# A change to a kernel

A Trainium2 kernel in raw Bass. Each change is traced through the code before it is run; then its result is given, and at the end why.

## The inputs

From the reference program:

~~~python
D_MODEL = 1024
BATCH = 1
SEQ = 128
DEPTH = 2
DEC_BATCH = 1
DEC_SEQ = 256
PAST_LEN = 128
GRID_W = 64
POOL_WIDTH = D_MODEL // 4
POOL_WINDOWS = (2, 4, 8, 16)
POOL_GROUPS = len(POOL_WINDOWS)
POOL_GC = POOL_WIDTH // POOL_GROUPS
ATTN_HEADS = 4
HEAD_DIM = 64
V_DIM = 2 * HEAD_DIM
ATTN_WIDTH = ATTN_HEADS * V_DIM
QK_WIDTH = ATTN_HEADS * 2 * HEAD_DIM
CONV_WIDTH = D_MODEL - POOL_WIDTH - ATTN_WIDTH
CONV_K = 31
MIX_WIDTH = POOL_WIDTH + ATTN_WIDTH + CONV_WIDTH
IN_WIDTH = POOL_WIDTH + 2 * QK_WIDTH + ATTN_WIDTH + 2 * CONV_WIDTH
AXIS_DIM = HEAD_DIM // 2
ROPE_THETA = 10000.0
N_GROUPS = 4
EXPERTS_PER_GROUP = 8
N_EXPERTS = N_GROUPS * EXPERTS_PER_GROUP
TOP_K = 2
EXPERT_FF = D_MODEL // 4
ALPHA = (2 * DEPTH) ** 0.25
BETA = (8 * DEPTH) ** -0.25
LN_EPS = 1e-5
Q_BLOCK = 128
kernel_name = "hybrid_pool_diffattn_conformer_hmoe_step"
~~~

The reference program's inputs, by name, type and shape:

~~~text
x_prompt: float32 [1, 128, 1024]
x_sample: float32 [1, 256, 1024]
cache_k: float32 [1, 2, 128, 4, 2, 64]
cache_v: float32 [1, 2, 128, 4, 128]
c: float32 [1, 1024]
c_ctx: float32 [1024]
w_mod: float32 [2, 1024, 6144]
b_mod: float32 [2, 6144]
w_in: float32 [2, 1024, 2304]
w_out: float32 [2, 1024, 1024]
pool_w: float32 [2, 4, 64, 64]
pool_scale: float32 [2, 256]
diff_lambda: float32 [2, 4, 64]
subln_g: float32 [2, 128]
conv_dw: float32 [2, 31, 256]
conv_ln_g: float32 [2, 256]
conv_ln_b: float32 [2, 256]
conv_pw: float32 [2, 256, 256]
ln1_g: float32 [2, 1024]
ln1_b: float32 [2, 1024]
ln2_g: float32 [2, 1024]
ln2_b: float32 [2, 1024]
router_grp: float32 [2, 1024, 4]
router_grp_b: float32 [2, 4]
router_exp: float32 [2, 1024, 32]
router_exp_b: float32 [2, 32]
w_gate: float32 [2, 32, 1024, 256]
w_up: float32 [2, 32, 1024, 256]
w_down: float32 [2, 32, 256, 1024]
~~~

## The kernel

This version passes the check below. Parts that the changes do not touch are left out, as marked.

~~~python
from contextlib import ExitStack
import math
import numpy as np
import concourse.bass as bass
from concourse import mybir
F32 = mybir.dt.float32
I32 = mybir.dt.int32
ALU = mybir.AluOpType
ACT = mybir.ActivationFunctionType
AX = mybir.AxisListType.X
ds = bass.ds
P = 128
D = 1024
# ... lines 14 to 17 left out
T = SEQ + LAT
NT = T // P
KD = D // P
GRID_W = 64
POOL = D // 4
# ... lines 23 to 27 left out
CONV = D - POOL - AW
TAPS = 31
AXIS = HD // 2
NG = 4
EPG = 8
NE = NG * EPG
FF = D // 4
ALPHA = (2 * DEPTH) ** 0.25
EPS = 1e-5
PAIRS = 2 * T
ST = PAIRS // P
W = 64
RING = 4
SLOT_COLS = 768
HALF = SLOT_COLS // 2
SLOT = KD * SLOT_COLS
NMOD = 6 * KD
MOD_STEPS = 6 * D // (2 * SLOT_COLS)
STEP_TILES = 2 * SLOT_COLS // P
GROUP_TILES = STEP_TILES // 4
USES = (4, 3, 3, 2)
MAIN_ROUNDS = NE // RING
# ... lines 50 to 56 stand in the diff
POOL_COLS = 2 * PP + SEQ + 2 * PP + LAT
POOL_LAT = 3 * PP + SEQ
POOL_N = POOL_COLS - 2 * PP
CP = TAPS // 2
GLU_COLS = 4 * CP + T
GLU_LAT = 3 * CP + SEQ
CONV_N = GLU_COLS - 2 * CP
CONV_LAT = 2 * CP + SEQ
VECS = [("b_mod", NMOD), ("pool_scale", POOL // P), ("subln_g", 1), ("conv_ln_g", CONV // P),
        ("conv_ln_b", CONV // P), ("ln1_g", KD), ("ln1_b", KD), ("ln2_g", KD), ("ln2_b", KD)]
VCOL, NVEC = {}, 0
for _name, _n in VECS:
    VCOL[_name] = NVEC
    NVEC += _n
CONST_COLS = [("ident", P), ("ones", P), ("rot", P), ("cos", LAT), ("sin", LAT),
              ("rank", NE), ("turns", MAX_TURNS), ("inv", 2 * POOL_N), ("tri", P), ("place", P),
              ("chunk", CHUNKS), ("sixty_fours", STEPS_64), ("tok", 2 * NT), ("tok_rank", 2 * NT), ("row", 1)]
def shape_constants():
    c = {}
    c["ident"] = np.eye(P)
# ... lines 77 to 79 left out
    half = AXIS // 2
    for j in range(P):
        if (j // half) % 2 == 0:
            rot[j + half, j] = -1.0
        else:
            rot[j - half, j] = 1.0
# ... lines 86 to 90 left out
    ang = coord[(p // AXIS) % 2, :] * inv[p % half][:, None]
# ... lines 92 to 95 left out
    c["chunk"] = np.tile(np.arange(CHUNKS), (P, 1))
# ... lines 97 to 109 left out
    table = np.concatenate([c[n].reshape(P, k) for n, k in CONST_COLS], axis=1).astype(np.float32)
    lam = np.array([0.8 - 0.6 * math.exp(-0.3 * l) for l in range(DEPTH)])
    lam = np.stack([lam, 1.0 - lam], axis=-1)[:, None, :].repeat(P, axis=1).astype(np.float32)
    return table, lam
class Signal:
    def __init__(self, sem, per_layer, step=1, credit=0):
        self.sem, self.per_layer, self.step, self.credit = sem, per_layer, step, credit
    def at(self, l, n):
        return (l * self.per_layer + n) * self.step + self.credit
class Steps:
# ... lines 120 to 125 left out
    def check(self):
        assert self.n == self.raised.per_layer, (self.raised.sem, self.n, self.raised.per_layer)
DVE_STEPS = 191
def build(nc, g, consts, lam_dram, u_rows, y_pairs, y_prompt, y_sample, new_k, new_v):
    with ExitStack() as ctx:
        def sb(name, shape, dt=F32):
            return ctx.enter_context(nc.sbuf_tensor(name, shape, dt))
        def signal(name, per_layer, step=1, credit=0):
            return Signal(ctx.enter_context(nc.semaphore(name)), per_layer, step, credit)
        ring = sb("ring", [P, RING, SLOT])
# ... lines 136 to 138 left out
        XS = 6912
        arena = sb("arena", [P, 2 * XS])
        pool_sums = sb("pool_sums", [P, 4 * POOL_COLS])
# ... lines 142 to 158 left out
        extra_tab = sb("extra_tab", [1, LISTED], I32)
        turns_tab = sb("turns_tab", [1, DEPTH], I32)
        row_idx = sb("row_idx", [P, 2 * CHUNKS], I32)
        extra_idx = sb("extra_idx", [P, 2, 2], I32)
        C, at = {}, 0
        for name, n in CONST_COLS:
            C[name] = cst[:, at:at + n]
            at += n
        ident = C["ident"]
        def place(base, *sizes):
            out, at = [], base
            for n in sizes:
                out.append(arena[:, at:at + n])
                at += n
            return out, at
        (mixT, qT, kT, ckT), end = place(0, KD * T, HEADS * T, HEADS * T, HEADS * PAST)
        assert end <= XS
        (vrow, cv, ck_rows, apad, glu, cacc, probs, dw_rows), end = place(
            XS, NT * AW, AW, QK, 2 * POOL_COLS, 2 * GLU_COLS, 2 * CONV_N, 4 * T, CONV)
        assert end <= 2 * XS
# ... lines 179 to 186 left out
        csil = arena[:, XS + NT * AW + AW + QK + 2 * POOL_COLS:][:, 0:2 * T].rearrange("p (c n) -> p c n", c=2)
# ... lines 188 to 190 left out
        uflat = uT[:].rearrange("p m t -> p (m t)")
        aT = uflat[:, 0:2 * T].rearrange("p (b k q) -> p b k q", b=2, k=NT)
        orow = uflat[:, 2 * T:2 * T + NT * AW].rearrange("p (t h e) -> p t h e", t=NT, h=HEADS)
        crow = uflat[:, 2 * T + NT * AW:2 * T + NT * AW + NT * CONV].rearrange("p (t n) -> p t n", t=NT)
        sumX = pool_sums[:, 0:2 * POOL_COLS].rearrange("p (c n) -> p c n", c=2)
        sumY = pool_sums[:, 2 * POOL_COLS:4 * POOL_COLS].rearrange("p (c n) -> p c n", c=2)
        mrow = arena[:, 0:2 * HALF].rearrange("p (b n) -> p b n", b=2)
        yk = arena[:, 0:NT * 2 * D].rearrange("p (t n) -> p t n", t=NT)
        urow = arena[:, XS:XS + NT * D].rearrange("p (t n) -> p t n", t=NT)
        ysum = urow
        hot = arena[:, XS + NT * D:XS + NT * D + 2 * NT * P].rearrange("p (i n) -> p i n", i=2 * NT)
        at_ = XS + NT * D + 2 * NT * P
        codes = arena[:, at_:at_ + 4 * NT * CHUNKS].rearrange("p (i n) -> p i n", i=2 * NT)
        at_ += 4 * NT * CHUNKS
# ... lines 205 to 211 stand in the diff
        hrow = arena[:, NT * 2 * D + FF:NT * 2 * D + 2 * FF].rearrange("p (b n) -> p b n", b=2)
        assert NT * 2 * D + 2 * FF <= XS and 2 * W == P and FF == 2 * P
        hT = krow[:, 0:FF].rearrange("p (b n) -> p b n", b=2)
        tri = C["tri"]
        ln_t = arena[:, XS + NT * AW:XS + NT * AW + (2 + KD) * T].rearrange("p (b n) -> p b n", b=2 + KD)
        xrow = arena[:, 0:NT * D].rearrange("p (t n) -> p t n", t=NT)
        at = [0]
        def rts(*shape):
            n = int(np.prod(shape))
            v = arena[:, at[0]:at[0] + n]
            at[0] += n
            return v if len(shape) == 1 else v.rearrange("p (a b) -> p a b", a=shape[0])
        lg = rts(NT, NG + NE)
        og = rts(NT, NG)
        gtmp = rts(NT, NG)
        o12 = rts(2 * NT, NE)
        o1, o2 = o12[:, 0:NT], o12[:, NT:]
        etmp, asg = rts(NT, NE), rts(NT, NE)
        prod = rts(2 * NT, NE)
        over = rts(NE, STEPS_64)
        over6 = rts(2 * NT, STEPS_64)
        ce, cb = rts(NE), rts(NE + 1)
        code_big = rts(2 * CHUNKS)
        upto = rts(LISTED, NE)
        r3 = sb("r3", [P, 12, NT])
        gmax, gsum, gw, m1, m2, cm, q, w1, w2, rq, gcm, _ = [r3[:, i, :] for i in range(12)]
        r6 = sb("r6", [P, 6, 2 * NT])
        c12, e12, r12, j12, p12, b12 = [r6[:, i, :] for i in range(6)]
# ... lines 240 to 246 stand in the diff
        bstat = sb("bstat", [P, NT, 6])
        cstat = sb("cstat", [P, NT, 4])
        rms = sb("rms", [P, 2, NT * HEADS])
        ps = ctx.enter_context(nc.psum_tensor("ps", [P, 8, 512], F32))
        s_cst = signal("const_loaded", 0, 16)
        s_xin = signal("x_rows_loaded", 0, 16)
        s_cin = signal("cond_loaded", 0, 16)
        s_xt = signal("x_turned", 0)
        s_ctl = signal("tables_zeroed", 0)
        s_crow = signal("cond_rows_silu", 0)
        s_cT = signal("cond_transposed", 0)
        s_sT = signal("cond_ready", 0)
        s_zero = signal("zeros_written", 0)
        vec_loaded = signal("vec_loaded", len(VECS) + 2, 16)
        vec_ready = signal("vec_transposed", 1, credit=1)
# ... lines 262 to 265 left out
        lam_ready = signal("lambda_ready", 1, credit=1)
# ... lines 267 to 271 left out
        slot_done = [signal(f"slot_done{s}", USES[s], credit=1) for s in range(RING)]
        slot_loaded = [signal(f"slot_loaded{s}", USES[s], 32) for s in range(RING)]
        glu_cols_loaded = signal("glu_columns_loaded", 1, 16)
        exp_loaded = [signal(f"expert_loaded{s}", 0, 16) for s in range(RING)]
# ... lines 276 to 329 left out
        x_mid_dve = signal("x_mid_dve", KD // 2)
        u2_act = signal("u2_act", KD // 2)
        u2_dve = signal("u2_dve", KD // 2)
        logits_ready = signal("logits_ready", 1)
        urow_turned = signal("urow_turned", 6)
        urow_ready = signal("urow_ready", 6)
        gdiff = signal("group_diff", 1)
        gexp = signal("group_exp", 1)
        ediff = signal("expert_diff", 1)
        eexp = signal("expert_exp", 1)
        assign_ready = signal("assignment", 1)
        ranks_ready = signal("ranks", 1)
        codes_ready = signal("chunk_codes", 1)
        code_sums = signal("code_sums", 1)
# ... lines 344 to 351 stand in the diff
        h_ready = signal("h_rows_ready", 0, credit=2)
        h_turned = signal("h_turned", 0, credit=2)
        hT_ready = signal("h_columns_ready", 0, credit=2)
# ... lines 355 to 361 stand in the diff
        out_k = signal("new_kv_stored", 2, 16)
        kv_free = signal("kv_rows_free", 1, credit=1)
        out_turned = signal("out_turned", 0)
        out_rows = signal("out_rows", 0)
        s_out = signal("y_stored", 0, 16)
        dve_self = signal("dve_step", DVE_STEPS)
        def engine_wait(eng):
            def wait(sig, l, n, alone=False):
                eng.wait_ge(sig.sem, sig.at(l, n))
                if alone:
                    eng.nop(nofuse=True)
            return wait
        def rounds_before(eng, l):
            turns = eng.value_load(turns_tab[0:1, 0:1], min_val=1, max_val=MAX_TURNS) if l else 0
            full = l * MAIN_ROUNDS
# ... lines 377 to 381 left out
        slot = [ring[:, s, :].rearrange("p (k n) -> p k n", k=KD) for s in range(RING)]
        gate_w = [ring[:, s, 0:KD * FF].rearrange("p (k f) -> p k f", k=KD) for s in range(RING)]
        up_w = [ring[:, s, KD * FF:2 * KD * FF].rearrange("p (k f) -> p k f", k=KD) for s in range(RING)]
        gate_up_w = [ring[:, s, 0:2 * KD * FF].rearrange("p (j k f) -> p j k f", j=2, k=KD) for s in range(RING)]
        down_w = [ring[:, s, 2 * KD * FF:3 * KD * FF].rearrange("p (k n) -> p k n", k=2) for s in range(RING)]
# ... lines 387 to 397 left out
        def _(sp):
# ... lines 399 to 402 left out
            for l in range(DEPTH):
                before, turns_before, slot_before = rounds_before(sp, l)
                def load_slot(s, use, parts, first=None):
                    sp.wait_ge(slot_done[s].sem, slot_before(s) + l * USES[s] + (use + 1))
                    sp.nop(nofuse=True)
                    for i, (dst, src) in enumerate(parts):
                        sp.dma_start(dst, src).then_inc((first if first and i == 0 else slot_loaded[s]).sem, 16)
# ... lines 410 to 420 left out
                load_slot(0, 1, [(slot[0][:, :, POOL:SLOT_COLS], cols(w_in, c0, c0 + 2 * CONV, 0, KD)),
                                 (slot[0][:, 0:h2, 0:POOL], cols(w_in, 0, POOL, 0, h2)),
                                 (slot[0][:, h2:KD, 0:POOL], cols(w_in, 0, POOL, h2, KD))], first=glu_cols_loaded)
# ... lines 424 to 432 left out
                sp.dma_start(tail_w, cols(w_out, SLOT_COLS, D, 0, KD)).then_inc(tail_loaded.sem, 16)
                load_mod(2)
                load_mod(3)
                def load_experts(n, expert, used):
                    for i in range(n):
                        e = expert(i)
                        sp.wait_ge(slot_done[i].sem, used(i) + l * USES[i] + (USES[i] + 1))
                        sp.nop(nofuse=True)
                        sp.dma_start(gate_w[i], g["w_gate"][l:l + 1, ds(e, 1)].rearrange(
                            "o a (p k) f -> p (o a k) f", k=KD)).then_inc(exp_loaded[i].sem, 16)
                        sp.dma_start(up_w[i], g["w_up"][l:l + 1, ds(e, 1)].rearrange(
                            "o a (p k) f -> p (o a k) f", k=KD)).then_inc(exp_loaded[i].sem, 16)
                        sp.dma_start(down_w[i], g["w_down"][l:l + 1, ds(e, 1)].rearrange(
                            "o a (k p) n -> p (o a k) n", p=P)).then_inc(exp_loaded[i].sem, 16)
                with sp.Fori(0, MAIN_ROUNDS) as r:
                    load_experts(RING, lambda i: r * RING + i, lambda i: slot_before(i) + r)
                wait(chunks_ready, l, 1, alone=True)
                turns = turns_now(sp, l)
                with sp.Fori(0, turns) as r:
                    load_experts(2, lambda i: sp.value_load(extra_tab[0:1, ds(r * 2 + i, 1)], min_val=0, max_val=NE - 1),
                                 lambda i: slot_before(i) + MAIN_ROUNDS + r)
        @block.gpsimd
# ... lines 455 to 467 stand in the diff
                wait(vec_ready, l, 0, alone=True)
                for name, n in VECS:
                    pool.dma_start(vec_rows[VCOL[name]:VCOL[name] + n, :], row(name, n)).then_inc(vec_loaded.sem, 16)
                wait(lam_ready, l, 0, alone=True)
                pool.dma_start(lam_in[:], g["diff_lambda"][l:l + 1]).then_inc(vec_loaded.sem, 16)
                pool.dma_start(lam_c[:], lam_dram[l:l + 1].rearrange("o p c -> (o p) c")).then_inc(vec_loaded.sem, 16)
                wait(layer_x, l, KD, alone=True)
                pool.dma_start(dw_rows[0:TAPS, :], g["conv_dw"][l:l + 1].rearrange("o k n -> (o k) n")).then_inc(taps_loaded.sem, 16)
                pool.dma_start(ck_rows, g["cache_k"][0, l:l + 1].rearrange("o t h m d -> (o t) (h m d)")).then_inc(mix_loaded.sem, 16)
                pool.dma_start(cv, g["cache_v"][0, l:l + 1].rearrange("o t h e -> (o t) (h e)")).then_inc(mix_loaded.sem, 16)
                pool.dma_start(conv_pw[:], g["conv_pw"][l:l + 1].rearrange("o (k p) n -> p (o k) n", p=P)).then_inc(mix_loaded.sem, 16)
                for b in range(4):
                    q = 64 * (b % 2)
                    pool.dma_start(pool_blk[q:q + 64, b // 2, q:q + 64], g["pool_w"][l:l + 1, b].rearrange(
                        "o c d -> (o c) d")).then_inc(mix_loaded.sem, 16)
                pool.dma_start(router_w[:, :, 0:NG], g["router_grp"][l:l + 1].rearrange(
                    "o (k p) n -> p (o k) n", p=P)).then_inc(rt_loaded.sem, 16)
                pool.dma_start(router_w[:, :, NG:], g["router_exp"][l:l + 1].rearrange(
                    "o (k p) n -> p (o k) n", p=P)).then_inc(rt_loaded.sem, 16)
                pool.dma_start(router_b[0:NG, :], g["router_grp_b"][l:l + 1].rearrange("o n -> n o")).then_inc(rt_loaded.sem, 16)
                pool.dma_start(router_b[NG:, :], g["router_exp_b"][l:l + 1].rearrange("o n -> n o")).then_inc(rt_loaded.sem, 16)
                wait(ck_copied, l, 2, alone=True)
                pool.dma_start(new_k[0, l:l + 1].rearrange("o t h m d -> (o t) (h m d)"), krow[:]).then_inc(out_k.sem, 16)
                wait(proj_act, l, 13, alone=True)
                pool.dma_start(new_v[0, l:l + 1].rearrange("o t h e -> (o t) (h e)"), vrow[:, 0, :]).then_inc(out_k.sem, 16)
                for t in range(NT):
                    wait(urow_ready, l, 2 * t + 2, alone=True)
                    pool.dma_start(u_rows.rearrange("(t q h) n -> t q (h n)", t=NT, h=2)[t], urow[:, t, :]).then_inc(u_stored.sem, 16)
# ... lines 496 to 541 stand in the diff
                pool.dma_start(dst, xrow[:, t, :]).then_inc(s_out.sem, 16)
            pool.wait_ge(s_out.sem, 16 * NT)
        @block.tensor
        def _(pe):
            wait = engine_wait(pe)
            mm, tr = nc.tensor.matmul, nc.tensor.transpose
            pe.wait_ge(s_cst.sem, 16)
            pe.wait_ge(s_xin.sem, 32)
            for m in range(KD):
                for t in range(NT):
                    last = tr(ps[:, m, t * P:(t + 1) * P], xrow[:, t, m * P:(m + 1) * P], ident)
                last.then_inc(s_xt.sem, 1)
            pe.wait_ge(s_crow.sem, 1)
            pe.wait_ge(layer_x.sem, 1)
            for v in range(2):
                last = tr(ps[:, 0, 8 * v:8 * v + 8], krow[0:8, 256 + v * P:256 + (v + 1) * P], ident[0:8, 0:8])
# ... lines 558 to 561 left out
            for l in range(DEPTH):
                before, turns_before, slot_before = rounds_before(pe, l)
                def vectors():
                    wait(vec_loaded, l, len(VECS) + 2)
                    tr(ps[:, 6, 0:NVEC], vec_rows[:], ident[0:NVEC, 0:NVEC]).then_inc(vec_ready.sem, 1)
                def mod_product(j, bank, ks):
                    sa, sb_ = MOD_SLOTS[j]
                    if ks[0] == 0:
                        for s, use in zip(MOD_SLOTS[j], MOD_USE[j]):
                            pe.wait_ge(slot_loaded[s].sem, l * (32 * USES[s]) + 32 * (use + 1))
                    for k in ks:
                        both = sT[:, 2 * k:2 * k + 32]
                        for g_ in range(4):
# ... lines 575 to 578 left out
                            if k == KD - 1:
                                last.then_inc((slot_done[s] if g_ % 2 else mod_rows).sem, 1)
                def mod_turn(j, bank):
                    wait(mod_rows_copied, l, j + 1)
                    for i in range(GROUP_TILES):
                        last = tr(ps[:, bank, i * P:(i + 1) * P], mrow[:, j % 2, i * P:(i + 1) * P], ident)
# ... lines 585 to 620 left out
                for c in range(2):
                    last = tr(ps[:, 5, 32 * c:32 * c + TAPS], dw_rows[0:TAPS, c * P:(c + 1) * P], ident[0:TAPS, 0:TAPS])
                last.then_inc(dw_ready.sem, 1)
                pe.wait_ge(slot_loaded[0].sem, l * (32 * USES[0]) + 64)
# ... lines 625 to 627 left out
                project(5, 0, P, sig=slot_done[0])
                pe.wait_ge(slot_loaded[1].sem, l * (32 * USES[1]) + 64)
                for n in range(8):
                    if n == 6:
                        pe.wait_ge(slot_loaded[2].sem, l * (32 * USES[2]) + 64)
                    project(6 + n, 1 + n // 6, (n % 6) * P, sig=slot_done[1] if n == 5 else proj_ready)
                    if n >= 1:
                        rotate(n - 1)
                for t in range(NT):
                    project(14 + t, 2, 2 * P, rows=t, sig=slot_done[2] if t == NT - 1 else proj_ready)
# ... lines 638 to 643 left out
                for h in range(HEADS):
                    last = tr(ps[:, 2, h * P:(h + 1) * P], ck_rows[:, h * P:(h + 1) * P], ident)
                last.then_inc(ck_turned.sem, 1)
                wait(proj_act, l, 14)
                for h in range(HEADS):
                    last = tr(ps[:, 3, h * P:(h + 1) * P], kT[:, h, 0:SEQ], ident)
                last.then_inc(ck_turned.sem, 1)
                wait(conv_done, l, 1)
                for t in range(NT):
# ... lines 653 to 655 left out
                    for c in range(2):
                        last = tr(ps[:, 6 + t // 2, (t % 2) * CONV + c * P:(t % 2) * CONV + (c + 1) * P],
                                  cacc[:, c, a:a + P], ident)
# ... lines 659 to 675 left out
                def turn(u):
# ... lines 677 to 679 left out
                    for k in range(1 if u % NT == 0 else NT):
                        last = tr(ps[:, 4 + u % 2, k * P:(k + 1) * P], probs[:, u % 2, 0, k * P:(k + 1) * P], ident)
# ... lines 682 to 701 left out
                def conv_back():
                    wait(scores_used, l, NU)
                    for c in range(2):
                        for t in range(NT):
                            last = tr(ps[:, 2 + c, t * P:(t + 1) * P], crow[:, t, c * P:(c + 1) * P], ident)
# ... lines 707 to 726 left out
                for h in range(HEADS):
                    wait(o_normed, l, h + 1)
                    for t in range(NT):
                        last = tr(ps[:, (6 + h) % 8, t * P:(t + 1) * P], orow[:, t, h, :], ident)
# ... lines 731 to 746 left out
                pe.wait_ge(slot_loaded[3].sem, l * (32 * USES[3]) + 64)
                wait(tail_loaded, l, 1)
                for m in range(KD):
# ... lines 750 to 756 left out
                    last.then_inc({5: slot_done[3], 7: tail_used}.get(m, y1_ready).sem, 1)
# ... lines 758 to 766 left out
                for t in range(NT):
                    last = tr(ps[:, 5, t * (NG + NE):(t + 1) * (NG + NE)], lgT[:, t * P:(t + 1) * P],
                              ident[0:NG + NE, 0:NG + NE])
                last.then_inc(logits_ready.sem, 1)
                for n in range(6):
                    t, h = n // 2, n % 2
                    if n >= 4:
                        wait(urow_ready, l, n - 3)
                    for m in range(4):
                        last = tr(ps[:, n % 4, m * P:(m + 1) * P], uT[:, 4 * h + m, t * P:(t + 1) * P], ident)
                    last.then_inc(urow_turned.sem, 1)
                wait(assign_ready, l, 1)
                mm(ps[:, 7, 0:NT * NE], tri, asg_flat, start=True, stop=False, skip_group_check=True)
                for n in range(NT, 0, -1):
                    last = mm(ps[:, 7, (NT + 1 - n) * NE:(NT + 1) * NE], C["ones"], asg_flat[:, 0:n * NE], start=False,
                              stop=(n == 1), skip_group_check=True)
                last.then_inc(ranks_ready.sem, 1)
                wait(codes_ready, l, 1)
                for i in range(2 * NT):
                    last = mm(ps[:, 7, 0:2 * CHUNKS], hot[:, i, :], codes[:, i, :], start=(i == 0), stop=(i == 2 * NT - 1))
# ... lines 787 to 797 stand in the diff
                    pe.wait_ge(xc_ready.sem, done + (i + 3))
                    pe.wait_ge(h_ready.sem, done + (i + 1))
                    for k in range(KD):
                        for half in range(2):
                            last = mm(ps[W * half:W * (half + 1), i % 2, 0:2 * P].rearrange("p (j f) -> p j f", j=2),
                                      xc[:, i % 2, k, :], gate_up_w[s][:, :, k, half * P:(half + 1) * P],
                                      start=(k == 0), stop=(k == KD - 1), tile_position=(0, W * half))
                    last.then_inc(gu_ready.sem, 1)
                def turn_h(done, i):
                    pe.wait_ge(h_ready.sem, done + (i + 3))
                    pe.wait_ge(hT_ready.sem, done + (i + 1))
                    tr(ps[:, 2 + 5 * (i % 2), 0:P], hrow[:, i % 2, :], ident).then_inc(h_turned.sem, 1)
                def down(done, i, s):
                    pe.wait_ge(hT_ready.sem, done + (i + 3))
                    pe.wait_ge(y_rows.sem, done + (i + 1))
                    for f in range(2):
                        for half in range(2):
                            last = mm(ps[W * half:W * (half + 1), 3 + i % 2, :], hT[:, i % 2, f * W:(f + 1) * W],
                                      down_w[s][:, f, half * 512:(half + 1) * 512],
# ... lines 817 to 849 stand in the diff
                        wait(z_ready, l, KD + m - 3)
                    for t in range(NT):
                        last = tr(ps[:, m % 4, t * P:(t + 1) * P], ysum[:, t, m * P:(m + 1) * P], ident)
                    last.then_inc(y2_ready.sem, 1)
                    if m >= 1:
                        layer_norm(1, m - 1)
                layer_norm(1, KD - 1)
            wait(layer_x, DEPTH, KD)
            for n in range(2 * NT):
                t, h = n // 2, n % 2
                for m in range(4):
                    last = tr(ps[:, n, m * P:(m + 1) * P], xT[:, 4 * h + m, t * P:(t + 1) * P], ident)
                last.then_inc(out_turned.sem, 1)
        @block.scalar
        def _(act):
# ... lines 865 to 875 left out
            for l in range(DEPTH):
                before, turns_before, slot_before = rounds_before(act, l)
# ... lines 878 to 881 left out
                def mod_rows_out(j, bank):
                    wait(mod_rows, l, 2 * j + 2)
                    for s, use in zip(MOD_SLOTS[j], MOD_USE[j]):
                        act.wait_ge(slot_done[s].sem, slot_before(s) + l * USES[s] + (use + 1 + 1))
# ... lines 886 to 896 left out
                def proj_wait(n):
                    if n == 5:
                        act.wait_ge(slot_done[0].sem, slot_before(0) + l * USES[0] + (2 + 1))
                    elif n == 11:
                        act.wait_ge(slot_done[1].sem, slot_before(1) + l * USES[1] + (2 + 1))
                    elif n == 16:
                        act.wait_ge(slot_done[2].sem, slot_before(2) + l * USES[2] + (2 + 1))
# ... lines 904 to 919 left out
                wait(kv_free, l, 0)
# ... lines 921 to 980 left out
                def squares_root(which):
# ... lines 982 to 985 left out
                    fn(ln_t[:, 1, :], ps[:, 5, 0:T], ACT.Sqrt, bias=epsc[:], scale=1.0 / D).then_inc(root_ready.sem, 1)
# ... lines 987 to 995 left out
                        modulate(m - 2 if i < KD // 2 else m, SH2, SC2, u2_act)
                wait(logits_T, l, 1)
                fn(lgT, ps[0:NG + NE, 6, 0:T], ID, bias=router_b[:]).then_inc(logits_copied.sem, 1)
                wait(gdiff, l, 1)
                fn(gtmp, gtmp, ACT.Exp).then_inc(gexp.sem, 1)
                wait(out_k, l, 2)
                for n in range(6):
                    t, h = n // 2, n % 2
                    wait(urow_turned, l, n + 1)
                    dst = urow[:, t, :].rearrange("q (k p) -> q p k", k=KD)[:, h * 64:(h + 1) * 64, :]
                    fn(dst, ps[:, n % 4, :].rearrange("q (p k) -> q p k", k=KD), ID).then_inc(urow_ready.sem, 1)
                wait(ediff, l, 1)
                fn(q, q, ACT.Exp).then_inc(eexp.sem, 1)
                def silu(done, i):
# ... lines 1010 to 1038 stand in the diff
                    act.dma_start(yk[:, t, :], y_pairs.rearrange("(t q r) n -> t q (r n)", t=NT, r=4)[t]).then_inc(y_loaded[t].sem, 16)
                scale_x()
                squares_root(1)
                for m in range(KD):
                    wait(normed, l, KD + m + 1)
                    fn(xT[:, m, :], uT[:, m, :], ID, bias=vcol("ln2_b", m), scale=vcol("ln2_g", m)).then_inc(layer_x.sem, 1)
            for n in range(2 * NT):
                t, h = n // 2, n % 2
                act.wait_ge(out_turned.sem, n + 1)
                fn(xrow[:, t, 512 * h:512 * h + 512], ps[:, n, :], ID).then_inc(out_rows.sem, 1)
        @block.vector
        def _(dve):
            wait = engine_wait(dve)
            v = nc.vector
# ... lines 1053 to 1055 left out
            for l in range(DEPTH):
                before, turns_before, slot_before = rounds_before(dve, l)
# ... lines 1058 to 1066 left out
                v.memset(arena[:, XS + NT * AW + AW + QK:XS + NT * AW + AW + QK + 2 * (POOL_COLS + GLU_COLS)],
# ... lines 1068 to 1215 left out
                def residual_norm(which):
                    o = which * KD
                    wait(mod_done, l, 2)
                    for m in range(KD):
# ... lines 1220 to 1222 left out
                        elif m == 5:
                            dve.wait_ge(slot_done[3].sem, slot_before(3) + l * USES[3] + (2 + 1))
# ... lines 1225 to 1234 left out
                    for m in range(KD):
                        v.scalar_tensor_tensor(uT[:, m, :], ps[:, 4, 0:T], -1.0 / D, uT[:, m, :], ALU.mult, ALU.add).then_inc(centred.sem, 1)
# ... lines 1237 to 1302 left out
                step(v.tensor_tensor(own_chunk, bn(C["chunk"], SIX, CHUNKS), bl(b12, SIX, CHUNKS), ALU.is_equal))
                own.add(v.tensor_tensor(codes[:, :, 0:CHUNKS], own_chunk, bl(C["tok"], SIX, CHUNKS), ALU.mult))
                v.tensor_tensor(codes[:, :, CHUNKS:], own_chunk, bl(C["tok_rank"], SIX, CHUNKS), ALU.mult).then_inc(codes_ready.sem, 1)
                nextra = cb[0:1, NE:NE + 1]
                own.add(v.tensor_tensor(upto[0:1], cb[0:1, 0:NE].unsqueeze(1).to_broadcast([1, LISTED, NE]),
                                        C["chunk"][0:1, 0:LISTED].unsqueeze(2).to_broadcast([1, LISTED, NE]), ALU.is_le))
                step(v.tensor_scalar(rnd[:, 0:MAX_TURNS], C["turns"][0:1], nextra, None, ALU.is_lt))
                own.add(v.tensor_reduce(extras_f[:], upto[0:1], AX, ALU.add))
                step(v.tensor_reduce(rnd[:, MAX_TURNS:], rnd[:, 0:MAX_TURNS], AX, ALU.add))
                wait(code_sums, l, 1)
                step(v.tensor_scalar(code_big, ps[:, 7, 0:2 * CHUNKS], 0.0, 100000.0, ALU.is_equal, ALU.mult))
                step(v.scalar_tensor_tensor(code_big, ps[:, 7, 0:2 * CHUNKS], 2.0, code_big, ALU.mult, ALU.add))
                v.tensor_scalar(row_idx[:], code_big, C["row"], None, ALU.add).then_inc(idx_ready.sem, 1)
                own.add(v.tensor_scalar(extra_tab[:], extras_f[:], -1.0, None, ALU.add))
                v.tensor_scalar(turns_tab[:, l:l + 1], rnd[:, MAX_TURNS:], 1.0, None, ALU.max).then_inc(chunks_ready.sem, 1)
                wait(gexp, l, 1)
                step(v.tensor_reduce(gsum, gtmp, AX, ALU.add))
                step(v.reciprocal(gw, gsum))
                wait(eexp, l, 1)
                step(v.tensor_scalar(rq, q, 1.0, None, ALU.add))
                step(v.reciprocal(cm, rq))
# ... lines 1324 to 1330 stand in the diff
                def hidden(done, i):
                    dve.wait_ge(silu_ready.sem, done + (i + 1))
                    dve.wait_ge(h_turned.sem, done + (i + 1))
                    v.tensor_tensor(hrow[:, i % 2, :], sg[:, i % 2, :], ps[:, i % 2, P:2 * P], ALU.mult).then_inc(h_ready.sem, 1)
                def columns(done, i):
                    dve.wait_ge(h_turned.sem, done + (i + 3))
                    v.tensor_copy(hT[:, i % 2, :], ps[:, 2 + 5 * (i % 2), 0:P]).then_inc(hT_ready.sem, 1)
                def chunk(done, i, ahead, follow):
                    columns(done, i)
                    if ahead:
                        copy_x(done, i + 2)
                    if follow:
                        hidden(done, i + 1)
                done = before * RING + turns_before * 2
# ... lines 1345 to 1347 left out
                with dve.Fori(0, MAIN_ROUNDS - 1) as r:
                    for i in range(RING):
                        chunk(done + r * RING, i, True, True)
                for i in range(RING):
                    chunk(done + (NE - RING), i, i + 2 < RING, i + 1 < RING)
                wait(chunks_ready, l, 1)
                turns = turns_now(dve, l)
                with dve.Fori(0, turns) as r:
                    at_done = before * RING + NE + (turns_before + r) * 2
                    for i in range(2):
                        copy_x(at_done, i)
                    hidden(at_done, 0)
                    for i in range(2):
                        chunk(at_done, i, False, i == 0)
                for t in range(NT):
                    wait(y_loaded[t], l, 1)
                    step(v.tensor_scalar(ysum[:, t, :], yk[:, t, D:2 * D], w2[:, t:t + 1], None, ALU.mult))
                    v.scalar_tensor_tensor(ysum[:, t, :], yk[:, t, 0:D], w1[:, t:t + 1], ysum[:, t, :], ALU.mult, ALU.add).then_inc(y_sum.sem, 1)
# ... lines 1366 to 1370 left out
_OUTPUTS = [(1, SEQ, D), (1, LAT, D), (1, DEPTH, SEQ, HEADS, 2, HD), (1, DEPTH, SEQ, HEADS, VD)]
def kernel(**inputs):
# ... lines 1373 to 1386 left out
    u_rows = nc.dram_tensor("u_rows", (2 * T, D // 2), F32, kind="Internal").ap()
    y_pairs = nc.dram_tensor("y_pairs", (4 * T, D // 2), F32, kind="Internal").ap()
    build(nc, aps, aps["consts"], aps["lam"], u_rows, y_pairs, *outs)
    r = run(nc, [arrays], core_ids=[0])
    return tuple(r.results[0][f"out_{i}"] for i in range(len(_OUTPUTS)))
~~~

## The check

Each version is built for the chip and then run in the instruction-level simulator with its race detector on. The run must end, and the outputs must be finite and agree with the reference within bounds. A version can fail by a data race, a semaphore race, a deadlock, NaN or inf, wrong values, a read of memory that it has not written, or a refusal by the build. The simulator fills memory that was never written with NaN and refuses most reads of bytes that still belong to an earlier tile.

## Change 1, to the kernel above

~~~diff
--- before.py
+++ after.py
@@ -50,7 +50,8 @@
 MAX_EXTRAS = PAIRS // (W + 1)
 MAX_TURNS = -(-MAX_EXTRAS // 2)
 LISTED = 2 * MAX_TURNS
-CHUNKS = NE + LISTED
+CHUNKS = NE + LISTED + 2
+XBUFS = 4
 STEPS_64 = -(-T // W) - 1
 BIG = 1e30
 PP = 8
@@ -205,7 +206,7 @@
         own_chunk = arena[:, at_:at_ + 2 * NT * CHUNKS].rearrange("p (i n) -> p i n", i=2 * NT)
         at_ += 2 * NT * CHUNKS
         assert at_ <= 2 * XS
-        xg = pool_sums[:, 0:D].rearrange("p (b n) -> p b n", b=2)
+        xg = arena[:, NT * 2 * D - XBUFS * D // 2:NT * 2 * D].rearrange("p (b n) -> p b n", b=XBUFS)
         xc = tail[:, 0:2 * KD * W].rearrange("p (b k n) -> p b k n", b=2, k=KD)
         yrow = tail[:, 2 * KD * W:2 * KD * W + D].rearrange("p (b n) -> p b n", b=2)
         sg = arena[:, NT * 2 * D:NT * 2 * D + FF].rearrange("p (b n) -> p b n", b=2)
@@ -240,7 +241,7 @@
         c1, c2 = c12[:, 0:NT], c12[:, NT:]
         asg_flat = asg.rearrange("p t n -> p (t n)")
         lgT = arena[0:NG + NE, at[0]:at[0] + T]
-        assert at[0] + T <= NT * 2 * D
+        assert at[0] + T <= NT * 2 * D - XBUFS * D // 2
         small = sb("small", [P, 2, 2, 4])
         rnd = sb("rnd", [1, MAX_TURNS + 1])
         extras_f = sb("extras_f", [1, LISTED])
@@ -344,8 +345,8 @@
         idx_ready = signal("row_indices", 1)
         chunks_ready = signal("extra_list", 1)
         u_stored = signal("u_rows_stored", NT, 16)
-        xg_loaded = [signal(f"chunk_x_rows{b}", 0, 16) for b in range(2)]
-        x_turned = signal("chunk_x_turned", 0, credit=2)
+        xg_loaded = [signal(f"chunk_x_rows{b}", 0, 16) for b in range(XBUFS)]
+        x_turned = signal("chunk_x_turned", 0, credit=XBUFS)
         xc_ready = signal("chunk_x_copied", 0, credit=2)
         gu_ready = signal("gate_up_ready", 0, credit=2)
         silu_ready = signal("silu_ready", 0)
@@ -355,7 +356,6 @@
         down_ready = signal("down_half_ready", 0)
         y_rows = signal("y_rows_copied", 0, credit=2)
         y_stored = [signal(f"y_rows_stored{b}", 0, 16) for b in range(2)]
-        y_free = signal("y_rows_free", 0, credit=2)
         extra_copied = signal("extra_indices", 0)
         y_loaded = [signal(f"y_pairs_loaded{t}", 1, 16) for t in range(NT)]
         y_sum = signal("y_pairs_added", NT)
@@ -455,13 +455,12 @@
         def _(pool):
             wait = engine_wait(pool)
             nc.gpsimd.memset(pool_blk[:], 0.0).then_inc(s_zero.sem, 1)
-            nc.gpsimd.memset(pool_sums[:], 0.0).then_inc(s_zero.sem, 1)
             for sig in slot_done + [vec_ready, lam_ready, x_turned, xc_ready, gu_ready, h_ready, h_turned, hT_ready, y_rows,
-                                    y_free, kv_free]:
+                                    kv_free]:
                 pool.sem_inc(sig.sem, sig.credit)
             pool.dma_start(krow[0:8, 0:P], g["c"][0].rearrange("(k p) -> k p", p=P)).then_inc(s_cin.sem, 16)
             pool.dma_start(krow[0:8, P:2 * P], g["c_ctx"].rearrange("(k p) -> k p", p=P)).then_inc(s_cin.sem, 16)
-            pool.wait_ge(s_zero.sem, 2)
+            pool.wait_ge(s_zero.sem, 1)
             for l in range(DEPTH):
                 def row(name, n):
                     return g[name][l:l + 1].rearrange("o (k p) -> (o k) p", p=P)
@@ -496,46 +495,40 @@
                 wait(out_k, l, 2, alone=True)
                 pool.sem_inc(kv_free.sem, 1)
                 before, turns_before, _ = rounds_before(pool, l)
-                def fetch(idx, done, half, i):
-                    pool.wait_ge(x_turned.sem, done + (i + 1))
+                done = before * RING + turns_before * 2
+                def fetch(idx, turned, b):
+                    pool.wait_ge(x_turned.sem, turned)
                     pool.nop(nofuse=True)
-                    pool.indirect_dma_start(xg[:, i % 2, :], None, u_rows, bass.IndirectOffsetOnAxis(ap=idx, axis=0),
-                                            bounds_check=2 * T - 1, oob_is_err=False).then_inc(xg_loaded[i % 2].sem, 16)
-                def put(idx, done, half, i, first=False):
-                    pool.wait_ge(y_rows.sem, done + (i + 3))
+                    pool.indirect_dma_start(xg[:, b, :], None, u_rows, bass.IndirectOffsetOnAxis(ap=idx, axis=0),
+                                            bounds_check=2 * T - 1, oob_is_err=False).then_inc(xg_loaded[b].sem, 16)
+                def put(idx, copied, b):
+                    pool.wait_ge(y_rows.sem, copied)
                     pool.nop(nofuse=True)
-                    pool.indirect_dma_start(y_pairs, bass.IndirectOffsetOnAxis(ap=idx, axis=0), yrow[:, i % 2, :], None,
-                                            bounds_check=4 * T - 1, oob_is_err=False).then_inc(y_stored[i % 2].sem, 16)
-                def freed(half, i):
-                    pool.wait_ge(y_stored[i % 2].sem, (half + (i // 2 + 1)) * 16)
-                    pool.sem_inc(y_free.sem, 1)
-                done, half = before * RING + turns_before * 2, before * RING // 2 + turns_before
+                    pool.indirect_dma_start(y_pairs, bass.IndirectOffsetOnAxis(ap=idx, axis=0), yrow[:, b, :], None,
+                                            bounds_check=4 * T - 1, oob_is_err=False).then_inc(y_stored[b].sem, 16)
                 wait(u_stored, l, NT)
                 wait(idx_ready, l, 1, alone=True)
-                for i in range(2):
-                    fetch(row_idx[:, i:i + 1], done, half, i)
+                for i in range(XBUFS):
+                    fetch(row_idx[:, i:i + 1], done + (i + 1), i)
                 for i in range(NE):
-                    if i + 2 < NE:
-                        fetch(row_idx[:, i + 2:i + 3], done, half, i + 2)
-                    put(row_idx[:, CHUNKS + i:CHUNKS + i + 1], done, half, i)
-                    if i >= 1:
-                        freed(half, i - 1)
-                freed(half, NE - 1)
+                    if i + XBUFS < NE + 2:
+                        fetch(row_idx[:, i + XBUFS:i + XBUFS + 1], done + (i + XBUFS + 1), i % XBUFS)
+                    put(row_idx[:, CHUNKS + i:CHUNKS + i + 1], done + (i + 3), i % 2)
                 wait(chunks_ready, l, 1, alone=True)
                 turns = turns_now(pool, l)
                 with pool.Fori(0, turns) as r:
-                    at_done = before * RING + NE + (turns_before + r) * 2
-                    at_half = (before * RING + NE) // 2 + (turns_before + r)
+                    first = done + (NE + r * 2)
                     for i in range(2):
-                        nc.gpsimd.tensor_copy(extra_idx[:, i, 0:1], row_idx[:, ds(NE + (r * 2 + i), 1)])
+                        nc.gpsimd.tensor_copy(extra_idx[:, i, 0:1], row_idx[:, ds(NE + (r * 2 + (i + 2)), 1)])
                         nc.gpsimd.tensor_copy(extra_idx[:, i, 1:2], row_idx[:, ds(CHUNKS + NE + (r * 2 + i), 1)]).then_inc(extra_copied.sem, 1)
                     pool.wait_ge(extra_copied.sem, (turns_before + r) * 2 + 2)
                     for i in range(2):
-                        fetch(extra_idx[:, i, 0:1], at_done, at_half, i)
+                        fetch(extra_idx[:, i, 0:1], first + (i + XBUFS + 1), i)
                     for i in range(2):
-                        put(extra_idx[:, i, 1:2], at_done, at_half, i)
+                        put(extra_idx[:, i, 1:2], first + (i + 3), i)
                     for i in range(2):
-                        freed(at_half, i)
+                        pool.wait_ge(xg_loaded[i].sem, (turns_before + r) * 16 + ((l + 1) * (NE // XBUFS) + l + 2) * 16)
+                        pool.wait_ge(y_stored[i].sem, (turns_before + r) * 16 + ((l + 1) * (NE // 2) + 1) * 16)
             for t in range(NT):
                 pool.wait_ge(out_rows.sem, 2 * t + 2)
                 dst = y_prompt[0] if t == 0 else y_sample[0, (t - 1) * P:t * P, :]
@@ -787,11 +780,11 @@
                 last.then_inc(code_sums.sem, 1)
                 wait(urow_ready, l, 6)
                 wait(idx_ready, l, 1)
-                def turn_x(done, half, i):
-                    pe.wait_ge(xg_loaded[i % 2].sem, (half + (i // 2 + 1)) * 16)
+                def turn_x(done, loaded, i, b):
+                    pe.wait_ge(xg_loaded[b].sem, loaded)
                     pe.wait_ge(xc_ready.sem, done + (i + 1))
                     for c in range(4):
-                        last = tr(ps[:, 5 + i % 2, c * P:(c + 1) * P], xg[:, i % 2, c * P:(c + 1) * P], ident)
+                        last = tr(ps[:, 5 + i % 2, c * P:(c + 1) * P], xg[:, b, c * P:(c + 1) * P], ident)
                     last.then_inc(x_turned.sem, 1)
                 def gate_up(done, used, i, s):
                     pe.wait_ge(exp_loaded[s].sem, used * 48 + 48)
@@ -817,33 +810,37 @@
                                       start=(f == 0), stop=(f == 1), tile_position=(0, W * half))
                             if f == 1:
                                 last.then_inc((slot_done[s] if half else down_ready).sem, 1)
-                def chunk(done, half, used, i, ahead, follow):
+                def chunk(done, loaded, used, i, ahead, follow):
                     turn_h(done, i)
                     if ahead:
-                        turn_x(done, half, i + 2)
+                        turn_x(done, loaded(i + 2), i + 2, (i + 2) % XBUFS)
                     down(done, i, i % RING)
                     if follow:
                         gate_up(done, used((i + 1) % RING) + (i + 1) // RING, i + 1, (i + 1) % RING)
-                done, half = before * RING + turns_before * 2, before * RING // 2 + turns_before
+                done = before * RING + turns_before * 2
+                def rows_loaded(i, b, r=0):
+                    extras = (turns_before + l) if b < 2 else 0
+                    return (extras + (l * (NE // XBUFS) + i // XBUFS + 1) + r) * 16
                 for i in range(2):
-                    turn_x(done, half, i)
+                    turn_x(done, rows_loaded(i, i), i, i)
                 gate_up(done, slot_before(0), 0, 0)
                 with pe.Fori(0, MAIN_ROUNDS - 1) as r:
                     for i in range(RING):
-                        chunk(done + r * RING, half + r * (RING // 2), lambda s: slot_before(s) + r, i, True, True)
-                last_done, last_half = done + (NE - RING), half + (NE - RING) // 2
+                        chunk(done + r * RING, lambda j: rows_loaded(j, j % XBUFS, r), lambda s: slot_before(s) + r, i, True, True)
+                last_done = done + (NE - RING)
                 for i in range(RING):
-                    chunk(last_done, last_half, lambda s: slot_before(s) + (MAIN_ROUNDS - 1), i, i + 2 < RING, i + 1 < RING)
+                    chunk(last_done, lambda j: rows_loaded(NE - RING + j, j % XBUFS), lambda s: slot_before(s) + (MAIN_ROUNDS - 1), i,
+                          i + 2 < RING, i + 1 < RING)
                 wait(chunks_ready, l, 1)
                 turns = turns_now(pe, l)
                 with pe.Fori(0, turns) as r:
-                    at_done, at_half = before * RING + NE + (turns_before + r) * 2, (before * RING + NE) // 2 + (turns_before + r)
+                    at_done = before * RING + NE + (turns_before + r) * 2
                     used = lambda s: slot_before(s) + (MAIN_ROUNDS + r)
                     for i in range(2):
-                        turn_x(at_done, at_half, i)
+                        turn_x(at_done, (turns_before + r) * 16 + ((l + 1) * (NE // XBUFS) + l + 1) * 16, i, i)
                     gate_up(at_done, used(0), 0, 0)
                     for i in range(2):
-                        chunk(at_done, at_half, used, i, False, i == 0)
+                        chunk(at_done, None, used, i, False, i == 0)
                 wait(y_sum, l, NT)
                 for m in range(KD):
                     if m >= 4:
@@ -1010,29 +1007,25 @@
                     act.wait_ge(gu_ready.sem, done + (i + 3))
                     act.wait_ge(h_ready.sem, done + (i + 1))
                     fn(sg[:, i % 2, :], ps[:, i % 2, 0:P], ACT.Silu).then_inc(silu_ready.sem, 1)
-                def take(done, used, i):
+                def take(done, half, used, i, later=False):
                     act.wait_ge(down_ready.sem, done + (i + 1))
-                    act.wait_ge(slot_done[i].sem, used(i) + l * USES[i] + (USES[i] + 1 + 1))
-                    act.wait_ge(y_free.sem, done + (i + 1))
+                    act.wait_ge(slot_done[i % RING].sem, used + l * USES[i % RING] + (USES[i % RING] + 1 + 1))
+                    if l or later or i >= 2:
+                        act.wait_ge(y_stored[i % 2].sem, (half + i // 2) * 16)
                     fn(yrow[:, i % 2, :], ps[:, 3 + i % 2, :], ID).then_inc(y_rows.sem, 1)
-                done = before * RING + turns_before * 2
+                done, half = before * RING + turns_before * 2, before * RING // 2 + turns_before
                 silu(done, 0)
-                with act.Fori(0, MAIN_ROUNDS - 1) as r:
-                    for i in range(RING):
-                        silu(done + r * RING, i + 1)
-                        take(done + r * RING, lambda s: slot_before(s) + r, i)
-                for i in range(RING):
-                    if i + 1 < RING:
-                        silu(done + (NE - RING), i + 1)
-                    take(done + (NE - RING), lambda s: slot_before(s) + (MAIN_ROUNDS - 1), i)
-                wait(chunks_ready, l, 1)
+                for i in range(NE):
+                    if i + 1 < NE:
+                        silu(done, i + 1)
+                    take(done, half, slot_before(i % RING) + i // RING, i)
                 turns = turns_now(act, l)
                 with act.Fori(0, turns) as r:
                     at_done = before * RING + NE + (turns_before + r) * 2
                     silu(at_done, 0)
                     silu(at_done, 1)
                     for i in range(2):
-                        take(at_done, lambda s: slot_before(s) + (MAIN_ROUNDS + r), i)
+                        take(at_done, (before * RING + NE) // 2 + (turns_before + r), slot_before(i) + (MAIN_ROUNDS + r), i, True)
                 for b in range(2):
                     act.wait_ge(y_stored[b].sem, ((before * RING + NE) // 2 + (turns_before + turns)) * 16)
                 for t in range(NT):
@@ -1324,7 +1317,7 @@
                 step(v.tensor_tensor(w1, gw, cm, ALU.mult))
                 step(v.tensor_tensor(w2, w1, q, ALU.mult))
                 def copy_x(done, i):
-                    dve.wait_ge(x_turned.sem, done + (i + 3))
+                    dve.wait_ge(x_turned.sem, done + (i + XBUFS + 1))
                     dve.wait_ge(gu_ready.sem, done + (i + 1))
                     v.tensor_copy(xc[:, i % 2].rearrange("p (h j) n -> p j h n", h=2),
                                   ps[:, 5 + i % 2, :].rearrange("p (j h n) -> p j h n", j=4, h=2)).then_inc(xc_ready.sem, 1)
~~~

### Trace

1. Hunks in order.
- Constants: CHUNKS gains 2 and XBUFS = 4.
- `xg` moves from `pool_sums` to the arena, with four buffers.
- The router scratch bound drops by 2048 columns.
- `xg_loaded` becomes four semaphores and `x_turned` gets credit 4.
- `y_free` goes.
- Pool: the `pool_sums` memset goes. `fetch` and `put` take explicit values, two chunks are prefetched past NE, and `freed` goes. The turn loop fetches the next pair and waits on `xg_loaded` and `y_stored`.
- PE: `turn_x` takes a wait value and a buffer.
- ACT: `take` waits on `y_stored`, the main rounds are unrolled, and `wait(chunks_ready, l, 1)` goes.
- DVE: the `copy_x` threshold changes.

2. Sizes. PAIRS = 768, MAX_EXTRAS = 768 // 65 = 11, MAX_TURNS = 6, LISTED = 12, CHUNKS = 46. The region after XS holds 3072 + 768 + 552 + 276 = 4668 columns, below 6912. Router scratch is under 2100 columns with `lgT`, below 4096. Bank 7 takes 2 * 46 = 92 columns. The highest prefetch index is 32 + 2 * 5 + 1 + 2 = 45, inside `row_idx`. These close.

3. `xg` is arena columns 6144 - 2048 = 4096 to 6144, in buffers of 512. Who held them before? `qT` spans 3072 to 4608 and `kT` 4608 to 6144. Their uses come before `u_stored` and `idx_ready`, both waited for before the first fetch. Rows that a gather skips keep old projection values, which are finite, and their outputs are skipped by `bounds_check=4 * T - 1`. The writers of `qT` and `kT` are in left-out lines. The printed layout shows no gap in them.

4. Does the removed memset leave anything unwritten? The printed lines tie the zeroed buffer to the old `xg`. From layer 1 on, the old gathers left data in its first 1024 columns, so the sums could not rely on zeros there. The DVE sum lines, and any other wait on `s_zero`, are left out, so neither decides here. The pool's own wait drops from 2 to 1, matching its one remaining memset.

5. Fetch waits. With credit 4 the first four wait for done + 1 to done + 4 and pass. Fetch i + 4 waits for done + i + 5, meaning chunk i was turned, and uses buffer i % 4. At i = 0, chunk 4 goes to buffer 0 after chunk 0. At i = 14, chunk 18 goes to buffer 2 after chunk 14. At i = 28 and 29, chunks 32 and 33 go to buffers 0 and 1 after chunks 28 and 29. At i = 30 the guard 34 < 34 stops it. Each buffer is released by its own reader.

6. PE counts. In layer 0, `rows_loaded(i, b, r)` gives i // 4 + 1 + r. Round 0 with j = 5 asks 2 loads of buffer 1, which are chunks 1 and 5. Round 3 with j = 2 asks 4 of buffer 2, chunk 14 being the fourth. The last, j = 31, asks 8 of buffer 3. Turn 0 asks 8 + 1 = 9 of buffers 0 and 1, the prefetch. Layer 1 adds `turns_before + l` for b < 2. Layer 0 made 8 + 1 + turns loads there, so it agrees. Only one load per semaphore is in flight, since each refill within a layer waits for the turn, and the pool's loop-end wait on `xg_loaded` covers the last pair before the next layer.

7. Turn loop, layer 0, r = 0. The pool fetches chunks 34 and 35 at done + 32 + i + 5, that is after chunks 32 and 33 were turned. PE turns both at the head of its loop without needing a put, so there is no cycle. The pool then waits for (8 + 2) * 16 on `xg_loaded[i]`: 8 main, 1 prefetch, 1 new. `y_stored[i]` is waited for at 17 * 16: 16 main and 1 extra. Both agree, and `extra_idx` is rewritten only after its gather and scatter ended. DVE's value done + i + 5 is credit 4 plus i + 1 turns.

8. `take`. i = 2 in layer 0 waits for `y_stored[0]` at 16, the store of chunk 0. i = 31 waits for 15 * 16, the store of chunk 29. Turn 0 waits for 16 * 16. The two layer-0 takes without a wait have no earlier store. Put i + 2 needs copy i + 2, which needs store i, so each semaphore has one store in flight. `slot_before(i % RING) + i // RING` equals the old value.

9. ACT reads `turns_tab` without `chunks_ready`. Is the write ordered? DVE writes the table before any `hidden`, and ACT's `silu` waits for `h_ready` raised by `hidden`. The Trainium skill's PSUM page calls the VectorE queue strict FIFO. The kernel also lets `codes_ready` stand for the earlier write of `codes[:, :, 0:CHUNKS]`. Those waits sit on ACT's activations, though, and the same page says sequencer instructions wait only for dispatch of earlier ones. `turns_now` is left out, so this stays a lesser risk.

10. Who else writes the new home of `xg`? `yk = arena[:, 0:NT * 2 * D]` is columns 0 to 6144, so `yk[:, 2, :]` is columns 4096 to 6144, the whole of `xg`. ACT writes it by `act.dma_start(yk[:, t, :], ...)`, after only `act.wait_ge(y_stored[b].sem, ...)` for both b.

11. Do those waits cover every gather into `xg`? Gathers of turned chunks, yes: gather, `xg_loaded` on PE, turn, copy, gate-up, down, `take`, put, `y_stored`. The last pair is different. With turns = 1 in layer 0, the pool issues gathers 34 and 35 into columns 4096 to 5120, and PE never turns them. Their only increments are on `xg_loaded[0]` and `xg_loaded[1]`, the tenth each. The only wait for those before the next layer is the pool's, at the loop's end. ACT waits for 17 * 16 on each `y_stored`, which scatters 32 and 33 raise, and then starts the `yk` load.

12. Could the pool's order supply the edge? The gathers are issued before the scatters, but the pool's wait on `xg_loaded` comes after `put` was issued, and nothing carries it to ACT. The Trainium skill's DMA page says two DMAs through the same engine are not ordered and that the completion semaphore is the ordering an author has. It also describes the semaphore increment as strongly ordered behind earlier writes of its SDMA engine. That may protect the silicon, but it makes no declared edge from the gather's own semaphore. Rows past the listed chunks should be skipped as out of bounds, so the values may survive, yet the access still names `xg[:, b, :]`.

13. Remaining places. The leftover gathers' reads of `u_rows` end before the next layer's stores, by the pool's loop-end wait. DVE rewrites `row_idx` only after `yk` was loaded and summed. Main scatters have ended by the final `y_stored` counts.

14. Weighing. Counts, buffer rotation, sizes and the cycle check hold. The fault met first is in layer 0: the last speculative gathers write arena columns 4096 to 5120 on the pool's queue, while ACT's load writes `yk[:, 2, :]` over the same bytes after waiting only for `y_stored`. No printed wait joins them on any schedule. The ACT table read ranks second. The forecast is a data race. The main doubt is whether the detector takes a later completion on the pool's queue as covering the earlier gather.

Verdict before the run: it fails with a data race (chance of passing: 30 in 100).

### Result

The version passed the check. It also gave the right result on a Trainium2 chip.

## Why change 1 passed

A near version failed with a data race:

~~~text
RaceCondition: Single-core race (core 0)
WRITE(extra_idx) without proper synchronization with prior op READ(extra_idx) that updates y_rows_stored0 to 544, but this WRITE only waited on y_rows_stored0 >= 528.
Prior Instruction I-1472 :  PL DMACopy out=[dt.float32@y_pairs_set:[[512, 1536], [1, 512]]] in=[dt.float32@tail_set+1024:[[2048, 128], [1, 512]], dt.int32@extra_idx_set+1:[[4, 128], [1, 1]], R[Pool_val_1535_1470]] queue=qPoolDynamic mode=Copy oob_is_err=False cce_op=AluOpType.bypass single_packet=False ant_dge_precooked=False  update:S[y_rows_stored0]+=16
[cut]
~~~

From that version to this one:

~~~diff
--- before.py
+++ after.py
@@ -529,4 +529,5 @@
                     for i in range(2):
                         pool.wait_ge(xg_loaded[i].sem, (turns_before + r) * 16 + ((l + 1) * (NE // XBUFS) + l + 2) * 16)
+                        pool.wait_ge(y_stored[i].sem, (turns_before + r) * 16 + ((l + 1) * (NE // 2) + 1) * 16)
             for t in range(NT):
                 pool.wait_ge(out_rows.sem, 2 * t + 2)
~~~

The easiest place to break was the turn loop. `freed` is gone, and each turn rewrites `extra_idx` with `nc.gpsimd.tensor_copy`, although the previous turn's `put(extra_idx[:, i, 1:2], ...)` reads its indices from there. The line that keeps this right is `pool.wait_ge(y_stored[i].sem, (turns_before + r) * 16 + ((l + 1) * (NE // 2) + 1) * 16)`.

The near version lacks only that line. Its message names a scatter that raises `y_rows_stored0` to 544 = 34 * 16 while the rewrite is covered only to 528 = 33 * 16. This likely is layer 1, turn 0, after one turn in layer 0: 16 + 1 + 16 stores come before, and the scatter is the 34th. The 528 is what ACT's `take` waits for there, and it reaches the pool through `y_rows`. The restored line asks for (1 + 32 + 1) * 16 = 544. The remaining `xg_loaded` wait covers gathers issued before the scatter, so it cannot cover the scatter.

The deciding rule, from the message, is that the scatter's read of its indices is over for the writer once the writer has waited, directly or through another engine, for the count that the scatter raises, and that a wait for the count before it is not enough. The gather waits, buffer rotation and `take` counts agree by recount.

The trace in hindsight. Steps 11 and 12 went wrong, and step 14 built the forecast on them. They held that no wait joins the last gathers to the load of `yk[:, 2, :]`. Both gathers are issued before the last scatters on the pool's queue, and ACT waits for those scatters' full counts. The Trainium skill's DMA page says that SWDGE posts its +1 from all 16 engines, and that each such increment lands only after every earlier write of that engine. Step 12 cited the strong ordering and then set it aside as protecting only silicon. The pass shows that the detector did not object; likely it counts this order, but the output does not say so.

No moved bytes should meet either, though the access still names `xg[:, b, :]`. An empty chunk's code becomes 100000 through `code_big`, above `bounds_check=2 * T - 1`, and `turns` is meant to cover every listed extra (the values of `C["turns"]` are left out), so the leftover gathers should write no row. Step 12 saw this and did not let it decide.

Step 7 closed the real risk correctly. Step 9's doubt about ACT's table read brought no failure in either run.

To carry over. When per-buffer release signals are removed from a loop of indirect DMAs, check that the index tile's rewrite waits for each DMA that reads it. Before calling an earlier SWDGE gather unordered, check whether a later SWDGE DMA's full completion count is waited for.
